# A change to a kernel

A Trainium2 kernel in Tile. Each change is traced through the code before it is run; then its result is given, and at the end why.

## The inputs

From the reference program:

~~~python
D_MODEL = 1024
BATCH = 1
SEQ = 1024
DEPTH = 1
DEC_BATCH = 8
DEC_SEQ = 1
PAST_LEN = 1024
PAGE_SIZE = 128
HEAD_DIM = 64
N_HEADS_A = D_MODEL // 128
N_KV_A = N_HEADS_A // 4
GROUP_A = N_HEADS_A // N_KV_A
CMP_BLK = 32
CMP_STRIDE = 16
SLC_BLK = 64
N_SEL = 16
WINDOW = 512
Q_BLOCK = 128
C_CONV = D_MODEL // 2
CONV_W = 31
N_MEM = 256
N_HEADS_M = 4
D_FF = ((8 * D_MODEL // 3 + 127) // 128) * 128
FFN_CONV_W = 3
ROPE_THETA = 500000.0
ROPE_DIM = HEAD_DIM // 4
EPS = 1e-6
BIG = 1e9
N_ROW_COMP = 4
Q_A_COLS = N_HEADS_A * HEAD_DIM
KV_A_COLS = 3 * 2 * N_KV_A * HEAD_DIM
GATE_A_COLS = 3 * N_HEADS_A
GLU_COLS = 2 * C_CONV
Q_M_COLS = N_HEADS_M * HEAD_DIM
MERGE_COLS = 3 * D_MODEL
IN_COLS = Q_A_COLS + KV_A_COLS + GATE_A_COLS + GLU_COLS + Q_M_COLS + MERGE_COLS
kernel_name = 'nsa_conformer_memory_hybrid_step'
~~~

The reference program's inputs, by name, type and shape:

~~~text
x_prompt: float32 [1, 1024, 1024]
x_sample: float32 [8, 1, 1024]
cache_nsa: float32 [1, 80, 128, 4, 2, 64]
cache_win: float32 [1, 8, 512, 2, 2, 64]
cache_conv: float32 [1, 8, 30, 512]
cache_ffn: float32 [1, 8, 2, 2816]
cache_mem: float32 [1, 8, 256, 2, 4, 64]
page_table: int32 [8, 8]
mem_prompt: float32 [1, 256, 1024]
norm_attn: float32 [1, 1024]
w_in: float32 [1, 1024, 5656]
q_norm: float32 [1, 64]
k_norm: float32 [1, 3, 64]
cmp_pe: float32 [1, 2, 32, 64]
w_cmp: float32 [1, 2, 32, 64, 64]
w_o_nsa: float32 [1, 512, 1024]
conv_w: float32 [1, 31, 512]
conv_b: float32 [1, 512]
conv_ln_g: float32 [1, 512]
conv_ln_b: float32 [1, 512]
w_o_conv: float32 [1, 512, 1024]
norm_mem: float32 [1, 1024]
w_mem_kv: float32 [1, 1024, 512]
mq_norm: float32 [1, 64]
mk_norm: float32 [1, 64]
w_o_mem: float32 [1, 256, 1024]
w_out: float32 [1, 1024, 1024]
norm_ffn: float32 [1, 1024]
w_ffn_up: float32 [1, 1024, 5632]
ffn_conv_w: float32 [1, 3, 2816]
ffn_conv_b: float32 [1, 2816]
w_ffn_down: float32 [1, 2816, 1024]
~~~

## The kernel

This version passes the check below. Parts that the changes do not touch are left out, as marked.

~~~python
import bisect
import math
from contextlib import ExitStack
import concourse.bass as bass
import concourse.tile as tile
from concourse import mybir
F = mybir.dt.float32
R = mybir.dt.float32r
I32 = mybir.dt.int32
AF = mybir.ActivationFunctionType
OP = mybir.AluOpType
AX = mybir.AxisListType
PSUM = bass.MemoryType.PSUM
DRAM = bass.MemoryType.DRAM
T = 1032
TS = 1024
NB = 8
TW = 344
TH = 516
TP_ = 258
# ... lines 21 to 36 left out
class Plan:
# ... lines 38 to 74 left out
    def record(self, eng, method, f, a, k):
# ... lines 76 to 87 left out
        if "in_offset" in k:
            ins.append(k["in_offset"].ap)
# ... lines 90 to 93 left out
        if eng == "PE":
            name, b, _ = self.box(a[0])
            self.touch(o, "group " + name, b, None, k.get("start", True))
        if method == "activation" and a[2] not in (AF.Copy, AF.Square):
# ... lines 98 to 101 left out
        self.new.append(o)
# ... lines 103 to 108 left out
    def table(self, eng, fn):
# ... lines 110 to 114 left out
        self.new.append(o)
# ... lines 116 to 146 left out
    def flush(self):
        users, heaps, n = {}, {}, 0
        self.held = {"DVE": 0.0, "POOL": 0.0}
        for o in self.new:
            o.left = len(o.deps)
            for q in o.deps:
                users.setdefault(q, []).append(o)
# ... lines 154 to 157 left out
        while n:
            best = None
            for e, l in self.wait.items():
                f = self.free.get(e, 0.0)
                l = [o for o in l if o.alts is None or self.first(e, o)]
                if not l:
                    continue
# ... lines 165 to 183 left out
            self.done.append(o)
# ... lines 185 to 187 left out
            for u in users.pop(o, ()):
# ... lines 189 to 191 left out
    def deadlines(self, users):
# ... lines 193 to 197 left out
        for o in reversed(self.new):
# ... lines 199 to 201 left out
            for u in users.get(o, ()):
# ... lines 203 to 205 left out
                else:
                    d = min(d, u.due - lat - self.LAT.get((o.eng, u.eng), 200) - ns)
            o.due = d
        ks, ts, t = [], [], 0.0
        for o in sorted((o for o in self.new if o.eng == "PE" and not o.opt), key=lambda o: (o.prio, o.n)):
            t += o.ns
            ks.append(o.prio)
            ts.append(t)
        for o in self.new:
            if o.edf:
                o.prio = o.due
            else:
                i = bisect.bisect_left(ks, o.prio)
                o.prio = ts[i] if i < len(ks) else end + o.prio
# ... lines 220 to 225 left out
    def enter(self, o):
        o.ready = {e: max([self.after(q, e, raw) for q, raw in o.deps.items()] or [0.0]) for e in (o.alts or (o.eng,))}
        for e in o.ready:
            self.wait.setdefault(e, []).append(o)
    def finish(self, x, o):
        t = max(self.free.get(x, 0.0), o.ready[x])
# ... lines 232 to 237 left out
        if x == "POOL" and o.alts[x][3]:
            u = max(self.free.get("POOL", 0.0), o.ready[x], self.held["DVE"])
            apart = max(0.0, self.free.get("DVE", 0.0) - u) if self.held["DVE"] < self.free.get("DVE", 0.0) else 0.0
            mine = 0.0
            for q in self.wait.get("DVE", ()):
# ... lines 243 to 249 left out
    def first(self, e, o):
        end = self.finish(e, o)
        for x in o.alts:
            if x != e and self.finish(x, o) < end:
                return False
        return True
    def after(self, q, e, raw):
        if q.eng == e and not raw:
            return q.end
# ... lines 259 to 264 stand in the diff
    def __getattr__(self, method):
        f = getattr(self._e, method)
        if not self._p.on:
            return f
        return lambda *a, **k: self._p.record(self._n, method, f, a, k)
class Arena:
    def __init__(self, nc, words, table):
        self.nc, self.table, self.live, self.count, self.at, self.twin = nc, table, {}, 0, {}, {}
        self.base = -(-nc.sbuf_base // 32) * 32
        nc.alloc_sbuf_tensor("slab", [128, words], F)
    def tensor(self, name, shape, dtype, word):
        self.count += 1
        x = self.nc.alloc_sbuf_tensor_at(f"{name}_{self.count}", list(shape), dtype, offset=self.base + 4 * word).ap()
        self.at[x.tensor.name] = (word, word + math.prod(shape[1:]))
        return x
    def plain(self, x):
        if x.tensor.name not in self.twin:
            self.twin[x.tensor.name] = self.tensor("plain", x.shape, F, self.at[x.tensor.name][0])
        return self.twin[x.tensor.name]
class Scope:
    def __init__(self, arena, name):
        self.arena, self.name, self.tiles, self.turn = arena, name, {}, {}
        self.at, self.end = arena.table[name]
        self.start = self.at
        for n, x in arena.live.items():
            assert self.end <= x.start or x.end <= self.start, (name, n)
        arena.live[name] = self
    def tile(self, shape, dtype, name, bufs=1):
        l = self.tiles.setdefault(name, [])
        i = self.turn.get(name, -1) + 1
        self.turn[name] = i
        if i < bufs:
            n = math.prod(shape[1:])
            s = self.at
            self.at += -(-n // 8) * 8
            assert self.at <= self.end, (self.name, self.at - self.start)
            x = self.arena.tensor(name, shape, dtype, s)
            l.append(x)
        return l[i % min(bufs, len(l))]
    def close(self):
        del self.arena.live[self.name]
class Banks:
    def __init__(self, pool):
        ps = pool.alloc_psum_tensor("bank", [128, 8, 512], F).ap()
# ... lines 309 to 311 left out
    def use(self, **names):
        self.names = {k: [self.all[i] for i in v] for k, v in names.items()}
    def use_pairs(self, **names):
        self.names = {k: [self.pairs[i] for i in v] for k, v in names.items()}
    def __call__(self, name):
        i = self.turn.get(name, -1) + 1
        self.turn[name] = i
        return self.names[name][i % len(self.names[name])]
def drain(g):
    for _ in g:
        pass
# ... lines 323 to 332 left out
KB, PB, SB, HB, JB, LA = 2, 2, 3, 3, 2, 2
TP, VP = 2, 1
BK, BQ = 'av', 'aav'
PF = (0, 4, 1)
PW, OB = 2, 2
SK = 1
MB = 3
W4, PG, PFB, QL, KL, PHB = ("p", "p"), "a", 2, "v", "v", 4
# ... lines 341 to 347 stand in the diff
       "g1b": (50464, 52528), "ga": (43240, 45304), "acc": (37048, 43240), "acc0": (45824, 47904), "ra": (45304, 45824),
       "rb": (52528, 53200), "hpool": (8152, 25784), "yp": (8152, 24664),
       **{n: (25784 + a, 25784 + a + b) for n, (a, b) in _REL.items()}}
B4 = {'S': (4, 5, 6), 'PT': (2, 3, 1), 'PV': (7,), 'pj': (0,)}
FP, GSB, OTB, CVP = 0.0, 3, 4, 8e5
AH, BP = 2.5, 4.0
SLK = {'PE': 30.0, 'ACT': 30.0, 'DVE': 30.0, 'POOL': 30.0, 'SP': 60.0}
EDF = 0
# ... lines 356 to 360 left out
def _body(tc, nc, d, top):
    dp = top.enter_context(tc.tile_pool(name="dp", bufs=1, space=DRAM))
    plan = Plan()
    arena = Arena(nc, WORDS, LAY)
    plan.at = arena.at
    bank = Banks(nc)
    bank.use(pj=(0, 1), tr=(2, 3), S=(4, 5), nn=(6,), sm=(7,))
    cp, rp, rw = [Scope(arena, n) for n in ("cp", "rp", "rw")]
    act, vec, pool, pe, sp = [Engine(plan, n, e) for n, e in (("ACT", nc.scalar), ("DVE", nc.vector), ("POOL", nc.gpsimd),
                                                              ("PE", nc.tensor), ("SP", nc.sync))]
# ... lines 371 to 375 left out
    def hi(e, out, in_, scale=None):
        if e == "a":
            act.activation(out, in_, AF.Copy, scale=1.0 if scale is None else scale)
        elif e == "p":
            pool.tensor_scalar(out, in_, 1.0 if scale is None else scale, 0.0, op0=OP.mult, op1=OP.add)
        elif scale is None:
            vec.tensor_copy(out, in_)
        else:
            vec.tensor_scalar(out, in_, scale, None, op0=OP.mult)
    def lo(e, out, in_, h):
        (vec if e == "v" else pool).tensor_tensor(out, in_, h.bitcast(F), op=OP.subtract)
    def either(*forms):
        plan.record_any([(e._n, m, getattr(e._e, m), a, k) for e, m, a, k in forms])
    def hi_(out, in_, engines="ap"):
        f = {"a": (act, "activation", (out, in_, AF.Copy), dict(scale=1.0)),
# ... lines 391 to 400 left out
    def halves2(z, x, f):
        act.activation(z, f, AF.Copy, scale=V("hs"))
        vec.scalar_tensor_tensor(x, f, V("hm"), z.bitcast(F), OP.mult, OP.add)
    ident = cp.tile([128, 128], F, name="ident")
# ... lines 405 to 418 left out
    def add_chunk(ap, n):
        ids = []
        for k0 in range(0, n, 4):
            m = min(4, n - k0)
            ids.append((len(specs), k0, m))
            specs.append((ap[:, k0:k0 + m], m))
        return ids
# ... lines 426 to 428 left out
    def w_dma(i):
# ... lines 430 to 432 left out
        if plan.opt:
            plan.prio = ws.get("prio", 5e5)
# ... lines 435 to 437 left out
    def w_split(i):
        keep = plan.prio
        if plan.opt:
            plan.prio = ws.get("prio", 5e5)
        n = specs[i][1]
        t = wt_tiles.pop(i)
# ... lines 444 to 446 left out
        hi(he[i % len(he)], h[:, :n], t[:, :n])
        lo(le[i % len(le)], l[:, :n], t[:, :n], h[:, :n])
# ... lines 449 to 463 left out
        pe.matmul(ps, wh, xh, start=start, stop=False, **k)
        pe.matmul(ps, wh, xl, start=False, stop=False, **k)
        pe.matmul(ps, wl, xh, start=False, stop=stop, **k)
    def unit(ids, ps, X, ks):
        c, nth = 0.0, 0
        for (i, k0, n) in ids:
            mine = [k for k in range(k0, k0 + n) if k in ks]
            if not mine:
                continue
            wh, wl = w_get(i)
            for k in mine:
                xh, xl = X(k)
                mm3(ps, wh[:, k - k0], wl[:, k - k0], xh, xl, k == ks[0], k == ks[-1])
                c += 3 * (ps.shape[-1] / 2.4 + 3)
                nth += 1
                if nth % 2 == 0:
                    yield c
                    c = 0.0
        if c:
            yield c
    def rstd(ss, c, y0, ty, n):
        p = ss.shape[0]
        act.activation(y0, ss, AF.Ln, scale=c, bias=EPS)
        act.activation(y0, y0, AF.Exp, scale=-0.5)
        vec.scalar_tensor_tensor(ty, ss, EPS / c, y0, OP.add, OP.mult)
        vec.scalar_tensor_tensor(ty, ty, -0.5 * c, y0, OP.mult, OP.mult)
        vec.scalar_tensor_tensor(ty, ty, 1.5, y0, OP.add, OP.mult)
    hpool, ap_, xp_ = Scope(arena, "hpool"), Scope(arena, "ap"), Scope(arena, "x0")
    H = [(hpool.tile([128, 8, TW], R, name=f"hh{t}"), hpool.tile([128, 8, TW], R, name=f"hl{t}")) for t in range(3)]
# ... lines 493 to 497 left out
    cnD = dp.tile([4, 128, T], F, name="cnD")
    omD = dp.tile([2, 128, T], F, name="omD")
    gaD = dp.tile([24, T], F, name="gaD")
    gmD = dp.tile([24, 128, T], F, name="gmD")
    xD = dp.tile([2, 8, 128, TH], F, name="xD")
    gD = dp.tile([22, 128, T], F, name="gD")
    chunks = {}
    for m in range(4):
        chunks["a%d" % m] = None
    order = ["a0", "a1", "mem0", "mem1", "mem2", "mem3", "a2", "b0", "b1", "b2", "a3", "b3", "qm0", "qm1", "q0", "q1", "q2", "q3", "kv2", "kv4", "kv0", "kv1", "kv3", "kv5"] + ["gm%d" % m for m in range(24)]
    def src(n):
        s = n.rstrip("0123456789")
        m = int(n[len(s):])
        if s == "mem":
            return d.wmem[m]
# ... lines 513 to 519 stand in the diff
    ml = xp_.tile([128, 8, 256], R, name="ml")
    nrm = xp_.tile([128, 12, 3], F, name="nrm")
    vec.memset(nrm, 1.0)
    tiles = [(0, 128), (128, 128), (256, 88)]
    xns = {}
    def load_n(t):
        x = xp_.tile([128, 3, 1024], F, name="xn", bufs=2)
        for i, (o, n) in enumerate(tiles[:3 if t < 3 else 2]):
            sp.dma_start(x[:n, i], d.xN[t * TW + o:t * TW + o + n] if t < 3 else d.memN[o:o + n])
# ... lines 529 to 531 left out
    sp.dma_start(ident, d.ident)
    sp.dma_start(vt, d.vec)
    for _ in range(2):
# ... lines 535 to 537 left out
    def head_norm1(z, n, dim=128):
# ... lines 539 to 542 left out
        hi("p", sh[:dim, :n], sq[:dim, :n])
        lo("p", sl[:dim, :n], sq[:dim, :n], sh[:dim, :n])
        return sh, sl
    def head_norm2(z, n, shl, gain, out, dim=128):
        ss = bank("nn")
        pe.matmul(ss[:dim, :n], bd[:dim, :dim], shl[0][:dim, :n], start=True, stop=False)
        pe.matmul(ss[:dim, :n], bd[:dim, :dim], shl[1][:dim, :n], start=False, stop=True)
        y0 = ap_.tile([128, TW], F, name="y0", bufs=2)
        ty = ap_.tile([128, TW], F, name="ty", bufs=2)
        rstd(ss[:dim, :n], 1.0 / 64, y0[:dim, :n], ty[:dim, :n], n)
        vec.scalar_tensor_tensor(out, z, gain, ty[:dim, :n], OP.mult, OP.mult)
    def norm_in(t, gain, hh, hl):
        x = xns.pop(t)
        ts = tiles[:3 if t < 3 else 2]
        w = sum(n for _, n in ts)
        for i, (o, n) in enumerate(ts):
# ... lines 559 to 562 left out
        for i, (o, n) in enumerate(ts):
            a = (x[:n, i], x[:n, i], nrm[:n, 3 * t + i, 2:3], 1.0)
            either(*[(e, "tensor_scalar", a, dict(op0=OP.mult, op1=OP.mult)) for e in (pool, vec)])
        for k in range(8):
            tr = bank(("tr", "S")[k % 2])
            for i, (o, n) in enumerate(ts):
                pe.transpose(tr[:, o:o + n], x[:n, i, k * 128:(k + 1) * 128], ident[:n, :n])
            act.activation(hh[:, k], tr[:, :w], AF.Copy, scale=V(gain, k))
            vec.scalar_tensor_tensor(hl[:, k], tr[:, :w], V(gain, k), hh[:, k].bitcast(F), OP.mult, OP.subtract)
# ... lines 572 to 578 left out
    bp = Scope(arena, "bp")
    omT = bp.tile([128, 2, T], F, name="omT")
    vm = Scope(arena, "vm")
    VM = vm.tile([128, 2, 4, 128], R, name="VM")
    def memory():
        for m in range(4):
            ps = bank("pj")
            drain(unit(chunks["mem%d" % m], ps[:, :256], lambda k: (mh[:, k], ml[:, k]), range(8)))
            z = xp_.tile([128, TW], F, name="zm", bufs=4)
            act.activation(z[:, :256], ps[:, :256], AF.Copy)
# ... lines 589 to 592 left out
            else:
                tr = bank("tr")
                for t in range(2):
                    pe.transpose(tr[:, t * 128:(t + 1) * 128], z[:, t * 128:(t + 1) * 128], ident)
                i_ = tr[:, 0:256].rearrange("p (t h e) -> p t h e", t=2, h=2)
                c = 2 * (m - 2)
                hi("a", VM[:, :, c:c + 2, 0:64], i_)
                lo("v", VM[:, :, c:c + 2, 64:128], i_, VM[:, :, c:c + 2, 0:64])
            sp.dma_start(d.o_mem[m], z[:, :256])
        xp_.close()
    gp = Scope(arena, "gp")
# ... lines 604 to 609 left out
    def conv(c):
        plan.opt, plan.prio = True, 8e5 + c
        acc = CV[c][:, 0:TS]
        vec.tensor_scalar(acc, G[:, c, 0:TS], V("cw", c * 31), V("cb", c), op0=OP.mult, op1=OP.add)
        for k in range(1, 31):
            vec.scalar_tensor_tensor(acc, G[:, c, k:k + TS], V("cw", c * 31 + k), acc, OP.mult, OP.add)
        vec.tensor_copy(cst[:, c, :, 30], G[:, c, 30 + TS:30 + T])
# ... lines 617 to 619 left out
        vec.tensor_reduce(CV[c][:, TS:T], cp_, AX.X, OP.add)
        vec.tensor_scalar(CV[c][:, TS:T], CV[c][:, TS:T], V("cb", c), None, op0=OP.add)
        plan.opt, plan.prio = False, None
    def tok(t):
        return slice(t * TW, (t + 1) * TW)
# ... lines 625 to 633 left out
    def post(n, t, ps):
        s = n.rstrip("0123456789")
        m = int(n[len(s):])
        if s == "a":
            act.activation(G[:, m, 30 + t * TW:30 + (t + 1) * TW], ps, AF.Copy)
            return None
        if s == "b":
            sg = gp2.tile([128, TW], F, name="zS", bufs=4)
            act.activation(sg, ps, AF.Sigmoid)
            g = G[:, m, 30 + t * TW:30 + (t + 1) * TW]
            vec.tensor_tensor(g, g, sg, op=OP.mult)
            if t == 2:
                sp.dma_start(d.o_convp[:, m], G[:, m, TS:TS + 30])
                conv(m)
            return None
        if s in ("q", "qm") or n in ("kv2", "kv4"):
            z = gp2.tile([128, TW], F, name="zS", bufs=4)
            act.activation(z, ps, AF.Copy)
            shl = head_norm1(z, TW)
            o = cf(n)
            def second():
                gain = {"q": qg[:, 0:1], "qm": qg[:, 1:2], "kv": V("ks") if m == 2 else V("kw")}[s]
                if s == "qm":
                    head_norm2(z, TW, shl, gain, o[:, tok(t)])
                else:
# ... lines 659 to 661 left out
                    vec.tensor_tensor(sw, sw, ropeS[:, tok(t)], op=OP.mult)
                    pool.tensor_tensor(o[:, tok(t)], z, ropeC[:, tok(t)], op=OP.mult)
                    vec.tensor_tensor(o[:, tok(t)], o[:, tok(t)], sw, op=OP.add)
                if t == 2:
                    si = {"q": m, "qm": 8 + m, "kv": 4 if m == 2 else 5}[s]
                    vec.tensor_copy(smp[:, si], o[:, TS:T])
                    dst = {"q": qD, "qm": qmD}.get(s)
# ... lines 669 to 674 left out
        if s == "kv":
            o = cf(n)
            act.activation(o[:, tok(t)], ps, AF.Copy)
            if t < 2:
                return None
            def second():
                if m in (3, 5):
                    vec.tensor_copy(smp[:, 6 if m == 3 else 7], o[:, TS:T])
# ... lines 683 to 715 left out
    drain(project(["a0", "a1"], touter=True))
# ... lines 717 to 724 left out
    drain(project(["a2", "b0", "b1", "b2", "a3", "b3"]))
# ... lines 726 to 733 left out
        ps = bank("pj")
# ... lines 735 to 743 left out
    drain(project(["qm0", "qm1"]))
    drain(project(["q0", "q1", "q2", "q3", "kv2", "kv4", "kv0", "kv1", "kv3", "kv5"]))
# ... lines 746 to 750 left out
    def mem_attention():
# ... lines 752 to 773 left out
        st = {}
        def scores(h, ip):
            S = bank("S")
# ... lines 777 to 790 left out
        def values(h, ip):
# ... lines 792 to 796 left out
            ph = mp.tile([128, 512], R, name="mph", bufs=2)
            pl = mp.tile([128, 512], R, name="mpl", bufs=2)
# ... lines 799 to 801 left out
            pv = bank("sm")
# ... lines 803 to 821 left out
    def conv_norm():
        sp.dma_start(d.o_convs, cst)
        for t in range(3):
            ss = bank("nn")
# ... lines 826 to 836 left out
            ss = bank("nn")
# ... lines 838 to 864 left out
    def compress():
        kp = Scope(arena, "kc")
        wch, wcl, rtp = [], [], []
        for c in range(2):
# ... lines 869 to 878 left out
            rtp.append((kp.tile([128, 8, 256], R, name=f"rth{c}"), kp.tile([128, 8, 256], R, name=f"rtl{c}")))
            for par in range(2):
                for g in range(2):
                    i_ = rf[g * 64:(g + 1) * 64].rearrange("p (n l r) -> p n l r", l=8, r=2)[:, :, :, par]
                    hh, ll = (rtp[c][x][par * 64:(par + 1) * 64, :, g * 64:(g + 1) * 64].rearrange("p l n -> p n l") for x in range(2))
# ... lines 884 to 899 left out
        def ymm(c, rh, rl, n):
            Y = bank("sm")
# ... lines 902 to 909 left out
        for c in range(2):
            vec.memset((KCF, VCF)[c], 0.0)
            Y = ymm(c, rtp[c][0], rtp[c][1], 130)
# ... lines 913 to 916 left out
        for pair in range(4):
            RT = [(kp.tile([128, 8, 256], R, name=f"rth{c}"), kp.tile([128, 8, 256], R, name=f"rtl{c}")) for c in range(2)]
# ... lines 919 to 935 left out
            for c in range(2):
                Y = ymm(c, RT[c][0], RT[c][1], 256)
# ... lines 938 to 940 left out
    K12c = cp.tile([128, 2, 2, 64], R, name="K12c")
    VCP = cp.tile([64, 2, 128], R, name="VCP")
    dqs = _D0()
    def decode_prep():
# ... lines 945 to 997 left out
        for i in range(4):
# ... lines 999 to 1005 left out
            ss = bank("nn")
# ... lines 1007 to 1017 left out
        vec.tensor_tensor(KCF, KCF, sw, op=OP.add)
# ... lines 1019 to 1028 left out
        for grp in range(5):
# ... lines 1030 to 1044 left out
        S = bank("S")
# ... lines 1046 to 1054 left out
        Pc = kp.tile([64, 64], F, name="Pc")
        st = kp.tile([64, 8], F, name="cst_")
        vec.tensor_tensor_reduce(Pc, S[0:64, 0:64], cm, 1.0, 3e38, OP.add, OP.min, st[:, 0:1])
        act.activation(Pc, Pc, AF.Exp, bias=st[:, 0:1], scale=-1.0, accum_out=st[:, 1:2])
# ... lines 1059 to 1083 left out
        pv = bank("sm")
# ... lines 1085 to 1094 left out
    def decode():
        Qb, Qa, Qm, kn, vn, mk, g64 = dqs.Qb, dqs.Qa, dqs.Qm, dqs.kn, dqs.vn, dqs.mk, dqs.g64
        kp = Scope(arena, "ke")
# ... lines 1098 to 1117 left out
        def load_next():
            if todo:
                load(*todo.pop(0))
# ... lines 1121 to 1123 left out
        st = kp.tile([64, 16], F, name="dst")
# ... lines 1125 to 1128 left out
        for i, c in enumerate((1024, 1544)):
            vec.tensor_tensor(Sb[:, c:c + 8], Sn[0:64, i * 8:(i + 1) * 8], mn, op=OP.add)
        S = [bank("S"), bank("S"),
             bank("nn")]
        Sm = bank("sm")
        for b in range(NB):
            rs, rw, rm = raw.pop((0, b))
            for n, src_ in enumerate((rs[:, 0:4], rs[:, 4:8], rw, rm.rearrange("p c n -> p (c n)"))):
                kh = kp.tile([128, 512], R, name="kth", bufs=TB)
                kl = kp.tile([128, 512], R, name="ktl", bufs=TB)
                if n < 2:
                    tr = bank("tr")
                    for i in range(4):
                        pe.transpose(tr[:, i * 128:(i + 1) * 128], src_[:, i], ident)
                    src_ = tr
                hi("a" if n < 2 else KH, kh, src_)
                lo("v", kl, src_, kh)
                yield 440.0
                if n < 3:
                    mm3(S[n][0:64], Qb[0][:, b * 64:(b + 1) * 64], Qb[1][:, b * 64:(b + 1) * 64], kh, kl, b == 0, b == NB - 1)
# ... lines 1149 to 1158 left out
        for x in range(2):
            o = Sb[:, x * 512:(x + 1) * 512].rearrange("p (r s) -> p r s", r=4)
            vec.tensor_tensor_reduce(o, S[x][0:64].rearrange("p (r s) -> p r s", r=4),
                                     mke[:, None, :].to_broadcast([64, 4, 128]), 1.0,
                                     3e38 if x == 0 else st[:, 0:1], OP.add, OP.min, st[:, x:x + 1])
        vec.tensor_tensor_reduce(Sb[:, 1032:1544], S[2][0:64], zero.to_broadcast([64, 512]), 1.0, 3e38, OP.add, OP.min, st[:, 2:3])
        for c, i in ((1024, 1), (1544, 2)):
            vec.tensor_reduce(st[:, 4 + i:5 + i], Sb[:, c:c + 8], AX.X, OP.min)
        vec.tensor_tensor(st[:, 5:7], st[:, 5:7], st[:, 1:3], op=OP.min)
        act.activation(Sb[:, 0:1032], Sb[:, 0:1032], AF.Exp, bias=st[:, 5:6], scale=-1.0, accum_out=st[:, 7:8])
        act.activation(Sb[:, 1032:1552], Sb[:, 1032:1552], AF.Exp, bias=st[:, 6:7], scale=-1.0, accum_out=st[:, 8:9])
        vec.tensor_reduce(st[0:32, 11:12], Sm[0:32, 0:256], AX.X, OP.min)
        act.activation(Pm, Sm[0:32, 0:256], AF.Exp, bias=st[0:32, 11:12], scale=-1.0, accum_out=st[0:32, 12:13])
        vec.reciprocal(st[:, 9:11], st[:, 7:9])
        vec.tensor_tensor(st[:, 9:11], st[:, 9:11], g64[:, 1:3], op=OP.mult)
        vec.tensor_scalar(Sb[:, 0:1032], Sb[:, 0:1032], st[:, 9:10], None, op0=OP.mult)
        pool.tensor_scalar(Sb[:, 1032:1552], Sb[:, 1032:1552], st[:, 10:11], 1.0, op0=OP.mult, op1=OP.mult)
        vec.reciprocal(st[0:32, 13:14], st[0:32, 12:13])
        vec.tensor_scalar(Pm, Pm, st[0:32, 13:14], None, op0=OP.mult)
        yield 1.0
        P = kp.tile([128, 12, NB, 16], R, name="dP")
        Pn = kp.tile([8, 2, NB, 16], R, name="dPn")
        P2 = kp.tile([128, 2, NB, 8], R, name="dP2")
        def halves(o, i_, n):
            hi("a", o[..., 0:n], i_)
            lo("v", o[..., n:2 * n], i_, o[..., 0:n])
        cols = [j * 128 for j in range(8)] + [1032 + j * 128 for j in range(4)]
        for i0, n in ((0, 8), (8, 4)):
            tr = bank("tr")
            for i in range(n):
                pe.transpose(tr[:, i * 64:(i + 1) * 64], Sb[:, cols[i0 + i]:cols[i0 + i] + 128], ident[0:64, 0:64])
            for i in range(n):
                halves(P[:, i0 + i], tr[:, i * 64:(i + 1) * 64].rearrange("p (b h) -> p b h", h=8), 8)
            yield 400.0
        tr = bank("tr")
        for i, c in enumerate((1024, 1544)):
            pe.transpose(tr[0:8, 64 + i * 64:128 + i * 64], Sb[:, c:c + 8], ident[0:64, 0:64])
        for t in range(2):
            pe.transpose(tr[:, t * 32:(t + 1) * 32], Pm[:, t * 128:(t + 1) * 128], ident[0:32, 0:32])
# ... lines 1198 to 1202 left out
        for b in range(NB):
            rs, rw, rm = raw.pop((1, b))
            vS = kp.tile([128, 12, 2, 128], R, name="vS", bufs=VB)
            vM = kp.tile([128, 2, 2, 256], R, name="vM", bufs=VB)
            for i_, o in ((rs, vS[:, 0:8]), (rw.rearrange("p (t c) -> p t c", c=128), vS[:, 8:12]), (rm, vM)):
                hi(VH, o[:, :, 0], i_)
                lo(VL, o[:, :, 1], i_, o[:, :, 0])
            load_next()
            pv = bank("S")
            for t in range(12):
                pe.matmul(pv[0:16, 0:256], P[:, t, b], vS[:, t].rearrange("p x e -> p (x e)"), start=(t == 0), stop=False)
            for i in range(2):
                pe.matmul(pv[0:16, 0:256], Pn[:, i, b], vn[:, i].rearrange("p x e -> p (x e)"), start=False, stop=(i == 1))
# ... lines 1216 to 1221 left out
            act.activation(zs, pv[0:16, 0:256].rearrange("p (x e) -> p x e", x=2), AF.Copy)
            act.activation(zm, pm[0:8].rearrange("p (x c e) -> p x c e", x=2, c=2), AF.Copy)
# ... lines 1224 to 1232 left out
        for c in range(2):
            for par in range(2):
                vec.tensor_copy(omT[par * 64:(par + 1) * 64, c, TS:T], i_[par * 64:(par + 1) * 64, :, c, 2 * c + par])
        sp.dma_start(omD.rearrange("c p t -> p c t"), omT)
        kp.close()
        sc["dq"].close()
    def side():
        page_index()
        plan.opt, plan.prio = True, 9e5
# ... lines 1242 to 1250 left out
        kcp = sc["kcp"] = Scope(arena, "kcp")
# ... lines 1252 to 1256 left out
    ws["engines"] = ("a", "v")
    ws["lead"] = LEAD
    def gates(m):
        drain(project(["gm%d" % m]))
    drain(side())
    bp.close()
    plan.edf = EDF <= 2
    oD = dp.tile([4, 128, T], F, name="oD")
    q4 = Scope(arena, "q4")
# ... lines 1266 to 1282 stand in the diff
            w = slice(c * 512, (c + 1) * 512)
            hi("a", kk[:, 0, w], f[:, w])
# ... lines 1285 to 1294 stand in the diff
                halves2(q4.tile([128, 256], R, name="qz"), qs[:, j, c * 256:(c + 1) * 256], f[:, c * 256:(c + 1) * 256])
        QS[g, hp] = qs
    def build_g():
        gaf = load4()[:, 0]
        sp.dma_start(gaf[0:24], gaD[:, 0:TS])
        tr = bank("PT")
        for i in range(8):
            pe.transpose(tr[:, i * 24:(i + 1) * 24], gaf[0:24, i * 128:(i + 1) * 128], ident[0:24, 0:24])
        act.activation(GT, tr[:, 0:192].rearrange("p (i c) -> p i c", c=24), AF.Copy)
# ... lines 1304 to 1311 stand in the diff
                pe.transpose(tr[:, i * 128:(i + 1) * 128], f[:, (i0 + i) * 128:(i0 + i + 1) * 128], ident)
            for g in range(2):
                i_ = tr.rearrange("p (i g e) -> p i g e", i=4, g=2)[:, :, g]
                hi("a", VN[g, bi][:, i0:i0 + 4, 0:64], i_)
                lo("v", VN[g, bi][:, i0:i0 + 4, 64:128], i_, VN[g, bi][:, i0:i0 + 4, 0:64])
    pvs, oTs, ng = {}, {}, [0]
    def unit4(g, i, hp, br):
        bi = 0 if br == "s" else 1
# ... lines 1320 to 1326 stand in the diff
        plan.prio = late - AH
        for hh in range(2):
            q = qs[:, hh, i * 128:(i + 1) * 128]
            pieces = [(0, n)] if n <= 512 else [(0, n - 512), (n - 512, 512)]
            for x, (c, m) in enumerate(pieces):
                S = bank("S")
                for y in range(2):
                    pe.matmul(S[:, 0:m], q, kk[:, y, k0 + c:k0 + c + m], start=(y == 0), stop=(y == 1))
                last = x == len(pieces) - 1
                o = st[:, hh:hh + 1] if last else st[:, 16 + hh:17 + hh]
                init = 3e38 if x == 0 else st[:, 16 + hh:17 + hh]
                if br == "w":
                    mask = mw[:, 640 - n + c:640 - n + c + m]
                else:
                    mask = mw[:, 640 - m:640] if last else zero.to_broadcast([128, m])
                vec.tensor_tensor_reduce(P[:, hh, c:c + m], S[:, 0:m], mask, 1.0, init, OP.add, OP.min, o)
            act.activation(P[:, hh, :n], P[:, hh, :n], AF.Exp, bias=st[:, hh:hh + 1], scale=-1.0, accum_out=st[:, 4 + hh:5 + hh])
        if br == "w":
            S = bank("S")
# ... lines 1346 to 1355 stand in the diff
        if br == "w" and i == 0:
            vec.tensor_scalar(st[:, 10:12], st[:, 10:12], V("vd"), None, op0=OP.mult)
        c = (8 if br == "s" else 16) + h
        for hh in range(2):
# ... lines 1360 to 1366 stand in the diff
        groups = [kts[x:x + 2] for x in range(0, len(kts), 2)]
        if br == "w":
            groups.append(["c"])
            pvs[g, i, hp] = bank("PV")[:, len(pvs) % 2 * 256:len(pvs) % 2 * 256 + 256]
        pv = pvs[g, i, hp]
        for x, grp in enumerate(groups):
# ... lines 1373 to 1382 stand in the diff
            if PG[ng[0] % len(PG)] == "p" and w == 128:
                pf = P[:, :, grp[0] * 128:(grp[-1] + 1) * 128].rearrange("p h (y k) -> p y h k", k=128)
                u_, h_, l_ = [z[:, :m].rearrange("p (y h k) -> p y h k", h=2, k=128) for z in (tr, ph, pl)]
                hi("a", pf, u_)
                hi("p", h_, pf)
                lo("p", l_, pf, h_)
            else:
# ... lines 1390 to 1409 stand in the diff
    for m in range(GM1, 24):
        gates(m)
    plan.opt, plan.prio = False, None
    build_k(0, 1)
    build_q(0, 0)
    build_g()
    oz = q4.tile([128, 4, NB], F, name="oz4")
    for c in range(4):
        for hh in range(2):
            g = c // 2
            vec.tensor_copy(oz[hh * 64:(hh + 1) * 64, c], oS[g * 64:(g + 1) * 64, :, 2 * c + hh])
        sp.dma_start(oD[c, :, TS:T], oz[:, c])
# ... lines 1422 to 1424 left out
    keys4 = [(g, i, hp, br) for g in range(2) for hp in range(2) for i in ORD for br in "ws"]
    p0 = plan.count + 1000.0
    for n, (g, i, hp, br) in enumerate(keys4):
        if (i, br) == (ORD[3], "w"):
            plan.prio = p0 + n + BP
            if hp == 0:
                build_q(g, 1)
            elif g == 0:
                build_q(1, 0)
        if (g, i, hp, br) == (1, ORD[0], 0, "w"):
            plan.prio = p0 + n - 6.0
            build_k(1, 1)
            build_k(1, 0)
        plan.prio = p0 + n
        unit4(g, i, hp, br)
# ... lines 1440 to 1500 stand in the diff
    for h in range(2):
        for q in range(2):
            sp.dma_start(X2[h][:, 4 * q:4 * q + 4], d.xT[h, :, 4 * q:4 * q + 4])
    table("natural_log_exp_and_others")
    pieces = [slice(x * TP_, (x + 1) * TP_) for x in range(2)]
    XB = {n: [xb.tile([128, 4, TH], R, name=f"B{n}{x}") for x in "hl"] for n in "12"}
    defer = []
    def split(X, z, n):
        split_(X[0][n], X[1][n], z)
    def ffn_rstd(ss):
        y0 = wp.tile([128, TH], F, name="y0_")
        ty = wp.tile([128, TH], F, name="ty_")
        for x in range(2):
            rstd(ss[x][:, :TP_], 1.0 / 1024, y0[:, pieces[x]], ty[:, pieces[x]], TP_)
# ... lines 1515 to 1520 left out
        old = list(defer)
        del defer[:]
        for f in old:
            f()
    norm0 = []
    for h in range(2):
        ss = [bank("ss") for x in range(2)]
        for m in range(8):
# ... lines 1529 to 1535 stand in the diff
                sq = wp.tile([128, TP_], F, name="sq_", bufs=3)
                sh = wp.tile([128, TP_], R, name="sqh_", bufs=3)
                sl = wp.tile([128, TP_], R, name="sql_", bufs=3)
                act.activation(sq, z, AF.Square)
                hi("p", sh, sq)
                lo("v", sl, sq, sh)
                def sums(m=m, ss=ss[x], sh=sh, sl=sl):
                    pe.matmul(ss[:, :TP_], ones, sh, start=(m == 0), stop=False)
                    pe.matmul(ss[:, :TP_], ones, sl, start=False, stop=(m == 7))
                defer.append(sums)
            sp.dma_start(xD[h, m], X2[h][:, m])
            if h:
                act.activation(X2[1][:, m], X2[1][:, m], AF.Copy, scale=V("nf", m))
                if m > 3:
                    two_(X2[1][:, m - 4], X2[1][:, m], X2[1][:, m - 4], OP.subtract)
            if norm0:
                norm0.pop(0)()
        run_defer()
        if h == 0:
            ty0 = ffn_rstd(ss)
            for k in range(8):
                def one(k=k):
                    split(XB["12"[k // 4]], ffn_z(0, k, ty0), (slice(None), k % 4))
                norm0.append(one)
    yp.close()
    rw.close()
    plan.edf = EDF <= 5
    xt = Scope(arena, "xt")
    for n in "6753":
        XB[n] = [xt.tile([128, 4, TH], R, name=f"B{n}{x}") for x in "hl"]
    t2_ = arena.tensor("t2", [128, 4, TH], F, arena.at[XB["3"][1].tensor.name][0])
    uS = [us.tile([128, 2 + T], F, name=f"uS{i}") for i in range(2)]
    ty1 = ffn_rstd(ss)
# ... lines 1569 to 1597 left out
    def w_prep(j):
# ... lines 1599 to 1614 left out
        src_ = {"1": r[0, 0], "2": r[0, 1], "6": r[0, 0], "5": s1, "3": r[0, 1], "7": r[1, 0], "4": r[1, 1]}[p]
# ... lines 1616 to 1625 left out
        split_(h, l, src_)
# ... lines 1627 to 1629 left out
    def product(j, B, lead):
# ... lines 1631 to 1634 left out
        wh, wl = w_tiles.pop(("s", j))
# ... lines 1636 to 1638 left out
        ps = bk[n][{"1": "A", "6": "A", "7": "A", "4": "A", "5": "B", "3": "B", "2": "C"}[p]]
        for x in range(2):
            o = ps[:, x, :TP_]
# ... lines 1642 to 1646 left out
            elif x:
                yield 2, ps[:, :, :TP_]
    bk = {}
    bank.use_pairs(A=(0, 1), B=(2,), C=(3,))
    fs = Scope(arena, "fs")
# ... lines 1652 to 1657 left out
    def take_u(c, i):
# ... lines 1659 to 1661 left out
        vec.tensor_scalar(a[:, 0:TS], u[:, 2:2 + TS], w[2], V("fb", c), op0=OP.mult, op1=OP.add)
        vec.scalar_tensor_tensor(a[:, 0:TS], u[:, 1:1 + TS], w[1], a[:, 0:TS], OP.mult, OP.add)
        vec.scalar_tensor_tensor(a[:, 0:TS], u[:, 0:TS], w[0], a[:, 0:TS], OP.mult, OP.add)
        vec.tensor_copy(FS[:, c, :, 2], u[:, 2 + TS:2 + T])
        vec.tensor_copy(UO[:, c], u[:, TS:TS + 2])
# ... lines 1667 to 1669 left out
        vec.tensor_reduce(a[:, TS:T], s3, AX.X, OP.add)
        vec.tensor_scalar(a[:, TS:T], a[:, TS:T], V("fb", c), None, op0=OP.add)
        act.activation(a, a, AF.Gelu_apprx_tanh)
        gA[c] = a
    def up_product(j):
        n, p = seq[j]
        kind, pr = units[n]
        for x, ps in product(j, XB, UPL):
            def out(i, h):
                if kind == "u":
                    return uS[i][:, 2 + h * TH + x * TP_:2 + h * TH + (x + 1) * TP_]
                return vS[i, h][:, pieces[x]]
            if p in "167":
                act.activation(out(*{"1": (0, 0), "6": (0, 1), "7": (1, 1)}[p]), ps, AF.Copy)
# ... lines 1684 to 1686 left out
            elif kind == "u":
                act.activation(out(1, 0), ps, AF.Copy)
# ... lines 1689 to 1758 left out
    GB = [{}, {}]
# ... lines 1760 to 1763 left out
    def g_prep(g):
# ... lines 1765 to 1768 left out
        X = GB[g % 2]
# ... lines 1770 to 1791 left out
    drain(g_prep(0))
    j = nup
    written = set()
    for g in range(len(dgroups)):
# ... lines 1796 to 1800 left out
        for i28 in range(28):
            if i28 in GP:
                next(ahead, None)
            n, P = seq[j]
# ... lines 1805 to 1815 left out
            if i28 == 26:
                drain(ahead)
# ... lines 1818 to 1837 left out
def _constants():
# ... lines 1839 to 1842 left out
    def rope(pos):
        ang = pos.astype(f)[None, :] * inv[:, None]
        C = np.ones((64, len(pos)), f)
        S = np.zeros((64, len(pos)), f)
# ... lines 1847 to 1850 left out
    C, S = rope(np.concatenate([np.arange(1024), np.full(8, 1024)]))
    c["ropeC"], c["ropeS"] = np.concatenate([C, C]), np.concatenate([S, S])
    end = np.arange(64) * 16 + 31
    C, S = rope(end)
# ... lines 1855 to 1959 left out
        setattr(d, n, nc.dram_tensor(n, shape, F, kind="ExternalOutput").ap())
# ... lines 1961 to 1969 left out
~~~

## The check

Each version is built for the chip and then run in the instruction-level simulator with its race detector on. The run must end, and the outputs must be finite and agree with the reference within bounds. A version can fail by a data race, a semaphore race, a deadlock, NaN or inf, wrong values, a read of memory that it has not written, or a refusal by the build. The simulator fills memory that was never written with NaN and refuses most reads of bytes that still belong to an earlier tile. Tile gives a tile its slot at its first write; tiles of one tag take their slots in the order in which the code first writes them, while other ready work may be reordered; a deadlock over slots is found when the kernel is built.

## Change 1, to the kernel above

~~~diff
--- before.py
+++ after.py
@@ -259,6 +259,7 @@
         return q.end + q.lat + self.LAT.get((q.eng, e), 200)
 OTHER = {"DVE": "POOL", "POOL": "DVE"}
 PEN = 1.0
+G5 = (52160, 25784, 49840, 50872)
 class Engine:
     def __init__(self, plan, name, eng):
         self._p, self._n, self._e = plan, name, eng
@@ -341,7 +342,7 @@
 WORDS = 53200
 _REL = {"bp": (25344, 2072), "vm": (24320, 1024), "gp": (13080, 6768), "gp2": (0, 7928), "ap": (19848, 4472), "mp": (0, 8320),
         "x0": (0, 12680), "kcp": (20296, 2304), "kc": (0, 19488), "dq": (22600, 2744), "kd": (9712, 10584), "ke": (0, 21312),
-        "q4": (0, 27400), "e1": (0, 20640), "ep": (20640, 3784), "gp5": (20640, 3784)}
+        "q4": (0, 27400), "e5": (22680, 1376)}
 LAY = {"cp": (0, 1496), "rp": (1496, 6616), "rw": (6616, 8152), "fs": (6616, 8152), "xb": (28792, 37048), "xt": (8152, 24664),
        "x4": (24664, 28792), "wp": (24664, 28792), "x2": (37048, 45304), "us": (45304, 47904), "wx": (47904, 52512),
        "v1": (52512, 53200), "fa": (37048, 42216), "g0a": (8152, 16408), "g0b": (28792, 37048), "g1a": (16408, 28792),
@@ -513,7 +514,7 @@
         return d.w_in[{"a": W_A, "b": W_B, "qm": W_QM, "q": W_Q, "kv": W_KV, "gm": W_GM}[s] + m]
     for n in order:
         chunks[n] = add_chunk(src(n), 8)
-    wo_ids = [add_chunk(d.wo[m], 10) for m in range(8)]
+    wo_ids = {(br, m): add_chunk(d.wo[m][:, k0:k0 + n], n) for br, k0, n in ((2, 4, 2), (1, 0, 4), (0, 6, 4)) for m in range(8)}
     wout_ids = [[add_chunk(d.wout[m], 8) for m in range(8)] for _ in range(2)]
     plan.edf = EDF <= 0
     mh = xp_.tile([128, 8, 256], R, name="mh")
@@ -1266,17 +1267,31 @@
     zero = q4.tile([128, 1], F, name="zero")
     vec.memset(zero, 0.0)
     mw = q4.tile([128, 640], F, name="mw")
-    mc = q4.tile([128, 8, 64], F, name="mc")
+    mc = q4.tile([128, 8, 64], R, name="mc")
+    idr = q4.tile([128, 128], R, name="idr")
+    vcz = q4.tile([128, 2, 2, 128], R, name="vcz")
     sp.dma_start(mw, d.mw)
-    sp.dma_start(mc, d.mc)
+    sp.dma_start(arena.plain(mc), d.mc)
+    hi("a", mc, arena.plain(mc))
+    hi("a", idr, ident)
+    vec.memset(arena.plain(vcz), 0.0)
+    hi("a", vcz, arena.plain(vcz))
+    for r in range(2):
+        act.activation(vcz[r * 64:(r + 1) * 64, :, r], VCP.bitcast(F), AF.Copy)
     GT = q4.tile([128, 8, 24], F, name="GT")
-    VN, KK, QS = {}, {}, {}
+    KK, QS = {}, {}
+    place = [q4.tile([128, 2, T], R, name=n, bufs=2) for n in ("KK", "KK", "QS", "QS")]
+    VN = {(g, bi): q4.tile([128, 8, 128], R, name=f"VN{g}{bi}") for g in range(1) for bi in (1, 0)}
+    q4.tile([128, 16], F, name="pad")
+    place = [arena.at[x.tensor.name][0] for x in place + [VN[0, 1]]]
+    place.append(place[-1] + 2064)
+    VN.update({(1, bi): q4.tile([128, 8, 128], R, name=f"VN1{bi}") for bi in (1, 0)})
     bank.use(**B4)
     def load4():
         return q4.tile([128, 2, 1024], F, name="Ps", bufs=PB)
     def build_k(g, bi):
-        kk = q4.tile([128, 2, TS], R, name="KK", bufs=2)
-        f = arena.plain(kk)[:, 1]
+        kk = q4.tile([128, 2, T], R, name="KK", bufs=2)
+        f = arena.plain(kk)[:, 1, 0:TS]
         for r in range(2):
             sp.dma_start(f[r * 64:(r + 1) * 64], kvD[2 * bi, g * 64:(g + 1) * 64, 0:TS])
         for c in range(2):
@@ -1285,10 +1300,10 @@
             lo("v", kk[:, 1, w], f[:, w], kk[:, 0, w])
         KK[g, bi] = kk
     def build_q(g, hp):
-        qs = q4.tile([128, 2, TS], R, name="QS", bufs=2)
+        qs = q4.tile([128, 2, T], R, name="QS", bufs=2)
         for j in range(2):
             h = 4 * g + 2 * hp + j
-            f = arena.plain(qs)[:, j]
+            f = arena.plain(qs)[:, j, 0:TS]
             for r in range(2):
                 sp.dma_start(f[r * 64:(r + 1) * 64], qD[h // 2, (h % 2) * 64:(h % 2 + 1) * 64, 0:TS])
             for c in range(4):
@@ -1304,8 +1319,6 @@
     def build_v(bi):
         f = load4()[:, 0]
         sp.dma_start(f, kvD[1 + 2 * bi, :, 0:TS])
-        for g in range(2):
-            VN[g, bi] = q4.tile([128, 8, 128], R, name=f"VN{g}{bi}")
         for i0 in (4, 0):
             tr = bank("PT")
             for i in range(4):
@@ -1320,7 +1333,8 @@
         kk, qs = KK[g, bi], QS[g, hp]
         n = (i + 1) * 128 if br == "s" else min(i + 1, 5) * 128
         k0 = 0 if br == "s" else (i + 1) * 128 - n
-        P = q4.tile([128, 2, 1024 if br == "s" else 704], F, name="P" + br, bufs=2)
+        P = q4.tile([128, 2, 1024 if br == "s" else 640], F, name="P" + br, bufs=2)
+        Pc = q4.tile([128, 128], F, name="Pc", bufs=2) if br == "w" else None
         st = q4.tile([128, 24], F, name="st", bufs=6)
         h = 4 * g + 2 * hp
         late = plan.prio
@@ -1346,10 +1360,11 @@
             for hh in range(2):
                 q = qs[:, hh, i * 128:(i + 1) * 128]
                 for y in range(2):
-                    pe.matmul(S[:, hh * 64:(hh + 1) * 64], q, K12c[:, g, y], start=(y == 0), stop=(y == 1))
+                    pe.matmul(S[:, hh * 64:(hh + 1) * 64], q, K12c[:, g, y], start=(y == 0), stop=False)
+                pe.matmul(S[:, hh * 64:(hh + 1) * 64], idr, mc[:, i], start=False, stop=True)
+            vec.tensor_reduce(st[:, 2:4], S[:, 0:128].rearrange("p (h k) -> p h k", h=2), AX.X, OP.min)
             for hh in range(2):
-                vec.tensor_tensor_reduce(P[:, hh, 640:704], S[:, hh * 64:(hh + 1) * 64], mc[:, i], 1.0, 3e38, OP.add, OP.min, st[:, 2 + hh:3 + hh])
-                act.activation(P[:, hh, 640:704], P[:, hh, 640:704], AF.Exp, bias=st[:, 2 + hh:3 + hh], scale=-1.0,
+                act.activation(Pc[:, hh * 64:(hh + 1) * 64], S[:, hh * 64:(hh + 1) * 64], AF.Exp, bias=st[:, 2 + hh:3 + hh], scale=-1.0,
                                accum_out=st[:, 6 + hh:7 + hh])
         ns = 2 if br == "s" else 4
         vec.reciprocal(st[:, 8:8 + ns], st[:, 4:4 + ns])
@@ -1360,7 +1375,7 @@
             pool.tensor_scalar(P[:, hh, :n], P[:, hh, :n], st[:, 8 + hh:9 + hh], GT[:, i, c + hh:c + hh + 1], op0=OP.mult, op1=OP.mult)
         if br == "w":
             for hh in range(2):
-                pool.tensor_scalar(P[:, hh, 640:704], P[:, hh, 640:704], st[:, 10 + hh:11 + hh], GT[:, i, h + hh:h + hh + 1],
+                pool.tensor_scalar(Pc[:, hh * 64:(hh + 1) * 64], Pc[:, hh * 64:(hh + 1) * 64], st[:, 10 + hh:11 + hh], GT[:, i, h + hh:h + hh + 1],
                                    op0=OP.mult, op1=OP.mult)
         plan.prio = late
         kts = list(range(n // 128))
@@ -1373,10 +1388,18 @@
             tr = bank("PT")
             ph = q4.tile([128, 512], R, name="ph", bufs=PHB)
             pl = q4.tile([128, 512], R, name="pl", bufs=PHB)
-            w = 64 if grp[0] == "c" else 128
+            if grp[0] == "c":
+                pe.transpose(tr[:, 0:128], Pc, ident)
+                hi("v" if PG[ng[0] % len(PG)] == "v" else "a", ph[:, 0:128], tr[:, 0:128])
+                lo("v", pl[:, 0:128], tr[:, 0:128], ph[:, 0:128])
+                for p_ in (ph, pl):
+                    for hh in range(2):
+                        pe.matmul(pv[:, hh * 128:(hh + 1) * 128], vcz[:, g, hh], p_[:, 0:128], start=False, stop=False)
+                continue
+            w = 128
             m = len(grp) * 256
             for y, kt in enumerate(grp):
-                c = 640 if kt == "c" else kt * 128
+                c = kt * 128
                 for hh in range(2):
                     pe.transpose(tr[:w, (2 * y + hh) * 128:(2 * y + hh + 1) * 128], P[:, hh, c:c + w], ident)
             ng[0] += 1
@@ -1390,20 +1413,19 @@
                 hi("v" if PG[ng[0] % len(PG)] == "v" else "a", ph[:w, :m], tr[:w, :m])
                 lo("v", pl[:w, :m], tr[:w, :m], ph[:w, :m])
             for y, kt in enumerate(grp):
-                v = VCP[:, g] if kt == "c" else VN[g, bi][:, k0 // 128 + kt]
+                v = VN[g, bi][:, k0 // 128 + kt]
                 first = br == "w" and x == 0 and y == 0
                 pe.matmul(pv, v, ph[:w, y * 256:(y + 1) * 256], start=first, stop=False)
             for y, kt in enumerate(grp):
-                v = VCP[:, g] if kt == "c" else VN[g, bi][:, k0 // 128 + kt]
+                v = VN[g, bi][:, k0 // 128 + kt]
                 last = br == "s" and x == len(groups) - 1 and y == len(grp) - 1
                 pe.matmul(pv, v, pl[:w, y * 256:(y + 1) * 256], start=False, stop=last)
         if br == "s":
-            oT = q4.tile([128, 128], F, name="oT", bufs=OTB)
+            oT = q4.tile([64, 2, 128], F, name="oT", bufs=OTB // 2)
             z = q4.tile([64, 256], F, name="ez")
             act.activation(z, pv[64:128], AF.Copy)
-            for hh in range(2):
-                vec.tensor_tensor(oT[hh * 64:(hh + 1) * 64], pv[0:64, hh * 128:(hh + 1) * 128], z[:, hh * 128:(hh + 1) * 128], op=OP.add)
-            sp.dma_start(oD[2 * g + hp, :, i * 128:(i + 1) * 128], oT)
+            vec.tensor_tensor(oT.rearrange("p h q -> p (h q)"), pv[0:64], z, op=OP.add)
+            sp.dma_start(oD[2 * g + hp].rearrange("(h e) t -> e h t", h=2)[:, :, i * 128:(i + 1) * 128], oT)
     plan.opt, plan.prio = True, 9e5
     ws["engines"] = W4
     ws["prio"] = FP
@@ -1440,61 +1462,70 @@
     plan.prio = None
     q4.close()
     plan.edf = EDF <= 3
-    e1, ep = Scope(arena, "e1"), Scope(arena, "ep")
+    e5 = Scope(arena, "e5")
     table("sigmoid_and_others")
-    oC = [e1.tile([128, 4, T], R, name=f"oC{x}") for x in range(2)]
-    oM = [e1.tile([128, 2, T], R, name=f"oM{x}") for x in range(2)]
-    oN = [e1.tile([128, 4, T], R, name=f"oN{x}") for x in range(2)]
-    for x, (X, src_) in enumerate([((oC[0][:, c], oC[1][:, c]), cnD[c]) for c in range(4)] +
-                                   [((oM[0][:, c], oM[1][:, c]), omD[c]) for c in range(2)] + [((oN[0][:, c], oN[1][:, c]), oD[c]) for c in range(4)]):
-        f = ep.tile([128, T], F, name="ld5", bufs=3)
+    def load5(name, word, src_, silu=False):
+        X = arena.tensor(name, [128, 2, T], R, word)
+        f = arena.plain(X)[:, 1]
         sp.dma_start(f, src_)
-        if x < 4:
+        if silu:
             for t in range(3):
-                sg = ep.tile([128, TW], F, name="sg5", bufs=2)
+                sg = e5.tile([128, TW], F, name="sg5", bufs=2)
                 act.activation(sg, f[:, tok(t)], AF.Sigmoid)
                 vec.tensor_tensor(f[:, tok(t)], f[:, tok(t)], sg, op=OP.mult)
-        hi("a", X[0], f)
-        lo("v", X[1], f, X[0])
-    ep.close()
+        hi("a", X[:, 0], f)
+        lo("v", X[:, 1], f, X[:, 0])
+        return X
     ws["engines"] = ("p", "v")
     ws.pop("prio")
     hpool.close()
-    bank.use(pj=(0, 1, 2, 3, 4, 5), ss=(6, 7))
-    yp, gp5 = Scope(arena, "yp"), Scope(arena, "gp5")
+    bank.use(pj=(0, 4, 5, 6, 1, 2, 3, 7))
+    yp = Scope(arena, "yp")
     def pj():
         return bank("pj")
-    Y = [yp.tile([128, 8, T], R, name=f"y{x}") for x in range(2)]
-    branches = ((1, oC, 0, range(0, 4)), (2, oM, 4, range(4, 6)), (0, oN, 6, range(6, 10)))
-    gq = {}
-    def gate_load(m, br):
-        g = gp5.tile([128, T], F, name="g5", bufs=2)
-        sp.dma_start(g, gmD[br * 8 + m])
-        gq[m, br] = g
-    seq5 = [(m, b) for m in range(8) for b in branches]
-    gate_load(0, 1)
-    for n, (m, (br, X, k0, ks)) in enumerate(seq5):
-        if n + 1 < len(seq5):
-            gate_load(seq5[n + 1][0], seq5[n + 1][1][0])
-        g = gq.pop((m, br))
+    Y = [yp.tile([128, 8, T], R, name="yh"), [yp.tile([128, T], R, name="yl") for _ in range(8)]]
+    after = [place[5] + i * 2064 for i in range(5)]
+    gates5 = [arena.tensor("g5", [128, T], F, w) for w in G5]
+    branches = ((2, [("oM", place[2], omD[0]), ("oM", place[4], omD[1])]),
+                (1, [("oC", w, cnD[c], True) for c, w in enumerate((place[0], place[1], place[3], after[0]))]),
+                (0, [("oN", after[1 + c], oD[c]) for c in range(4)]))
+    seq5 = [(br, m) for br, _ in branches for m in range(8)]
+    gq, X5 = {}, {}
+    def gate_load(n):
+        br, m = seq5[n]
+        sp.dma_start(gates5[n % len(gates5)], gmD[br * 8 + m])
+    gate_load(0)
+    for x in branches[0][1]:
+        X5.setdefault(2, []).append(load5(*x))
+    for n, (br, m) in enumerate(seq5):
+        if n == 0:
+            for i in (1, 2):
+                gate_load(i)
+        if n + 3 < len(seq5):
+            gate_load(n + 3)
+        for b, l in branches[1:]:
+            if n >= (0 if b == 1 else 4) and len(X5.get(b, ())) < len(l):
+                X5.setdefault(b, []).append(load5(*l[len(X5.get(b, ()))]))
+        g = gates5[n % len(gates5)]
         act.activation(g, g, AF.Sigmoid)
+        X = X5[br]
         for t in range(3):
             ps = pj()
-            drain(unit(wo_ids[m], ps[:, :TW], lambda k: (X[0][:, k - k0, tok(t)], X[1][:, k - k0, tok(t)]), ks))
-            if br == 1:
-                yf = gp5.tile([128, TW], F, name=f"yf{t}", bufs=1)
-                gq["y", t] = yf
+            drain(unit(wo_ids[br, m], ps[:, :TW], lambda k: (X[k][:, 0, tok(t)], X[k][:, 1, tok(t)]), range(len(X))))
+            yf = arena.plain(Y[1][m])[:, tok(t)]
+            if br == 2:
                 vec.tensor_tensor(yf, ps[:, :TW], g[:, tok(t)], op=OP.mult)
             else:
-                yf = gq["y", t]
-                z = gp5.tile([128, TW], F, name="yz", bufs=2)
+                z = e5.tile([128, TW], F, name="yz", bufs=2)
                 vec.tensor_tensor(z, ps[:, :TW], g[:, tok(t)], op=OP.mult)
                 pool.tensor_tensor(yf, yf, z, op=OP.add)
-                if br == 0:
-                    hi("a", Y[0][:, m, tok(t)], yf)
-                    lo("v", Y[1][:, m, tok(t)], yf, Y[0][:, m, tok(t)])
-    gp5.close()
-    e1.close()
+        if br == 0:
+            for t in range(3):
+                yf = arena.plain(Y[1][m])[:, tok(t)]
+                hi("a", Y[0][:, m, tok(t)], yf)
+                lo("v", Y[1][m][:, tok(t)], yf, Y[0][:, m, tok(t)])
+    bank.use(pj=(0, 1, 2, 3, 4, 5), ss=(6, 7))
+    e5.close()
     plan.edf = EDF <= 4
     xs, wp, xb, us, wx, v1 = [Scope(arena, n) for n in ("x2", "wp", "xb", "us", "wx", "v1")]
     X2 = [xs.tile([128, 8, TH], F, name=f"x2{h}") for h in range(2)]
@@ -1529,7 +1560,7 @@
             for x in range(2):
                 ps = pj()
                 cols = slice(h * TH + x * TP_, h * TH + (x + 1) * TP_)
-                drain(unit(wout_ids[h][m], ps[:, :TP_], lambda k: (Y[0][:, k, cols], Y[1][:, k, cols]), range(8)))
+                drain(unit(wout_ids[h][m], ps[:, :TP_], lambda k: (Y[0][:, k, cols], Y[1][k][:, cols]), range(8)))
                 run_defer()
                 z = X2[h][:, m, pieces[x]]
                 vec.tensor_tensor(z, z, ps[:, :TP_], op=OP.add)
~~~

### Trace

1. The diff, hunk by hunk.
   - `G5` adds four SBUF word offsets.
   - `LAY` drops `e1`, `ep` and `gp5` and adds `e5` at (22680, 1376) relative to 25784.
   - `wo_ids` becomes a dict over (br, m), with chunks of 2, 4 and 4.
   - q4 setup: `mc` becomes R; `idr`, `vcz`, `pad` and the `place` list are new; KK and QS widen to T; VN is allocated ahead of `build_v`.
   - `unit4`: the compressed probabilities move from `P` to `Pc`; the mask enters through a matmul; the "c" group uses `vcz`; `oT` becomes [64, 2, 128].
   - Merge: `load5`, `gates5`, branch-major `seq5`, and `Y[1]` as a list of eight tiles named "yl".
   - The output projection reads `Y[1][k][:, cols]`.

2. q4 space in words.
   - zero 8, mw 640, mc 512, idr 128, vcz 512, GT 192: 1992.
   - KK 4128, QS 4128, four VN 4096, pad 16: 14360.
   - Ps 4096, Pw 2560, Pc 256, st 144, qz 256: 21672.
   - ph and pl 4096, oT 512, ez 256, oz4 32: 26568.
   - The limit is 27400, so 832 words (3328 bytes) remain. The printed tiles fit; lines 1422 to 1424 are left out and could add more, which is not guessed at.

3. Addresses of the hand-placed tensors.
   - The first KK is at 25784 + 1992 = 27776; then 29840, 31904 and 33968, ending at 36032. VN[0,1] is at 36032, VN[0,0] at 37056, pad at 38080, VN[1,1] at 38096.
   - `place[5]` = 36032 + 2064 = 38096. `after` is 38096, 40160, 42224, 44288, 46352, ending at 48416.
   - `e5` spans 48464 to 49840. Its tiles are sg5 2 x 344 and yz 2 x 344, which is 1376 exactly.
   - Gates occupy 49840–50872, 50872–51904, 52160–53192 and 25784–26816. The last ends below 27776, and 53192 is below `WORDS` = 53200.
   - No two simultaneously used merge tensors overlap.

4. Does pre-allocating KK and QS disturb rotation? The two `place` calls leave `turn` at 1; the next `build_k` gets i = 2 and returns `l[2 % 2]`, slot 0. Calls after that alternate, and `arena.plain(kk)[:, 1, 0:TS]` is the same storage under the F name. Rotation is intact.

5. Mask through the PE. `pe.matmul(..., idr, mc[:, i], start=False, stop=True)` takes two R operands, 128 rows, output 128 x 64. `idr` is filled by `hi("a", idr, ident)`, and `mc` by a DMA and an in-place Copy. The hh = 0 group is complete before hh = 1 starts in the same bank. The Trainium skill's PSUM page says a start clears written bits over the bank, not data, so columns 0 to 63 survive. A finite mask times the identity adds the same term as before. `tensor_reduce` then gives [128, 2] minima, and both Exp calls read them.

6. The "c" group. `Pc` columns are hh*64 + k, and both halves are written. The transpose places them on partitions hh*64 + k. `vcz` is zeroed, then rows r*64 to r*64+63 of `[:, :, r]` receive `VCP`; shapes are [64, 2, 128] on both sides. Thus `vcz[:, g, hh]` picks only head hh, and the output lands in `pv[:, hh*128:(hh+1)*128]`, the old layout. `start=False` continues the group opened at x = 0, and the later "s" unit closes it. Pool touches only SBUF.

7. `oT`. The upper PSUM half is copied into `z` at partitions 0–63, and the add fills [64, 256]. The DMA's view `"(h e) t -> e h t"` has shape [64, 2, 128] and sends (e, h) to row h*64 + e, as before.

8. Merge weights and operands. Specs order is (2, m = 0..7), then 1, then 0, matching `seq5`. Slices 4:6, 0:4 and 6:10 match the old `k0` and `ks`. X5[2] has two entries before n = 0; X5[1] grows at n = 0..3, complete before n = 8; X5[0] at n = 4..7, complete before n = 16. Gates: at n the load fills slot (n+3)%4, last used at n-1. At n = 0 loads 1, 2 and 3 are issued, and at n = 20 load 23. All are loaded before use in program order.

9. `Y[1]`: `[yp.tile([128, T], R, name="yl") for _ in range(8)]`. Do eight calls give eight tiles?
   - The signature is `def tile(self, shape, dtype, name, bufs=1)`, and no `bufs` is passed.
   - Call 0: i = 0, `if i < bufs` holds, so 1032 words are allocated at 8152 + 8256 = 16408.
   - Call 1: i = 1, the test fails, and `return l[i % min(bufs, len(l))]` is `l[1 % 1]` = `l[0]`.
   - Calls 2 to 7 likewise return `l[0]`. The Scope class is printed whole, so no other path exists.
   - All eight entries of `Y[1]` are therefore one [128, 1032] tensor. Contrast `name=f"hh{t}"` for H, and the explicit `bufs=2` in `place`.

10. Following it through the loop.
   - n = 0 (br 2, m = 0) writes `yf` = product times gate for the tokens. n = 1 (m = 1) writes the same words, losing m = 0; after n = 7 only m = 7 remains.
   - n = 8 to 15 (br 1) add all eight rows' products to that one buffer with `pool.tensor_tensor(yf, yf, z, op=OP.add)`.
   - n = 16 (br 0, m = 0) adds its own term, stores the rounded sum in `Y[0][:, 0]`, and leaves the small remainder in the buffer by `lo`. So row 0 holds branch 2 of m = 7, all eight branch-1 rows, and branch 0 of m = 0.
   - n = 17 (m = 1) starts from that remainder, so row 1 holds almost only its branch-0 term. The middle n = 20 and last n = 23 are the same.
   - The projection then reads the last remainder as the low part for every k.

11. Does the aliasing surface as a race or an unwritten read instead? Every write and read goes to one address range under names at one base, and the kernel's dependency record is by location (`plan.at = arena.at`), with real successive accesses ordered. The first touch is the branch-2 write, so no read precedes it. Sums of finite products remain finite. The build sees no space excess, since yp uses less than its 16512 words. The symptom is numeric only.

12. Forecast. The checks on addresses, rotation, mask, group, output layout and gates close. The fault in steps 9 and 10 occurs on every schedule: seven of eight model blocks lose their branch-1 and branch-2 terms, and block 0 gets other blocks' sums. This feeds the output projection and the residual for every token, far beyond rounding. Expected result: finite but wrong values. The unseen q4 lines are the only notable residual risk of an earlier refusal.

Verdict before the run: it gives wrong values (chance of passing: 3 in 100).

### Result

The version read memory that it had not written, or went out of bounds.

~~~text
RuntimeError: Attempt to read data for sbuf tensor plain_250_317 (id: 256) accessed memory that's potentially conflicting with
  - yl_237_304 (line 278, 
~~~

## Trying a fix

Step 9's single `yl` tile is the fault. The message, cut after "line 278,", names `yl_237_304` and its F twin `plain_250_317`: likely step 10's n = 17 add reading, as plain, bytes that `lo` wrote as `yl` at n = 16. Eight distinct names are needed.

~~~diff
--- before.py
+++ after.py
@@ -1484,5 +1484,5 @@
     def pj():
         return bank("pj")
-    Y = [yp.tile([128, 8, T], R, name="yh"), [yp.tile([128, T], R, name="yl") for _ in range(8)]]
+    Y = [yp.tile([128, 8, T], R, name="yh"), [yp.tile([128, T], R, name=f"yl{m}") for m in range(8)]]
     after = [place[5] + i * 2064 for i in range(5)]
     gates5 = [arena.tensor("g5", [128, T], F, w) for w in G5]
~~~

Each name now gets its own 1032 words and its own plain twin, so a row is written as plain, summed as plain, and becomes `yl` only at its last `lo`. The space is 8256 + 8 x 1032 = 16512 words, exactly what `yp` holds. The remaining risk is a numeric fault in the mask matmul, the "c" group or the merge that the refused read hid; steps 5 to 8 hold, so a pass is expected. Chance of passing: 90 in 100.

The patched version passed the check.

The run confirms that separate tiles remove the refusal and that the outputs then agree with the reference; the patched version was not run on a chip. It does not show which instruction made the refused read. The patch cures the fault and takes back no part of the change. "Eight distinct names are needed" is false: one name with `bufs=8` also gives eight tiles.

## Why change 1 failed

The rule that decides the case is in the stated check: most reads of bytes that still belong to an earlier tile are refused. `arena.plain` gives a second tensor on the same words, so a sum kept under the F name may not be read under that name after `lo` has rewritten its bytes under the R name, unless the F name has written them again first.

Before the change, each running sum was in its own `gp5` tile, `yf{t}`, apart from `Y`, and `Y[1]` was one tile with a row for each m.

The values would be wrong on a chip too: the code overwrites seven blocks' branch-2 sums and adds every branch-1 term into one buffer. No chip run was made.

The trace in hindsight. Step 11 went wrong: "The symptom is numeric only." Steps 9 and 10 had found the shared `yl` tensor, and step 10 had stated the first access of the refused kind in program order, "n = 17 (m = 1) starts from that remainder". Step 11 tested for bytes never written, ordering, finiteness and space, and assumed that one address range makes names interchangeable.

The refused read stops the simulator before any output is compared, so step 12's forecast ranked a later symptom above the first one. Its sentence that the unseen q4 lines are "the only notable residual risk of an earlier refusal" was false for the same reason. The word totals in step 2, the addresses in step 3 and the buffer rotation in step 4 recount correctly, and the patched version passed with them unchanged.

To carry over. When a tile helper is called in a loop with one name and the results must live at the same time, count the distinct tensors that its `bufs` gives. Where a tensor and its same-address twin alternate, follow which name wrote each byte last before every read, since the check can stop there before wrong values are compared.
